# A change to a kernel

A Trainium2 kernel in raw Bass. Each change is traced through the code before it is run; then its result is given, and at the end why.

## The inputs

From the reference program:

~~~python
D_MODEL = 1024
BATCH = 1
SEQ = 256
DEPTH = 2
HEAD_DIM = 64
MOBA_HEADS = 8
MOBA_BLOCK = 256
MOBA_TOPK = 3
SB_HEADS = 8
MLA_HEADS = 8
MLA_Q_LORA = 256
MLA_KV_LORA = 128
MLA_NOPE = 64
MLA_ROPE = 32
MLA_V = 64
MLA_QK = MLA_NOPE + MLA_ROPE
ROPE_THETA = 500000.0
PARTIAL_ROT = HEAD_DIM // 4
Q_BLOCK = 128
D_FF = 2816
N_BRANCH = 3
BRANCH_W = 512
N_SUB = 3
EPS = 1e-6
MOBA_W = MOBA_HEADS * HEAD_DIM
SB_W = SB_HEADS * HEAD_DIM
SPLIT_1 = 3 * MOBA_W
SPLIT_2 = SPLIT_1 + 3 * SB_W
SPLIT_3 = SPLIT_2 + MLA_Q_LORA
SPLIT_4 = SPLIT_3 + MLA_KV_LORA
SPLIT_5 = SPLIT_4 + MLA_ROPE
N_IN = SPLIT_5 + N_BRANCH * D_MODEL
CHUNK = 64
N_MIXERS = 2
N_LAYERS_A = (DEPTH + 1) // 2
N_LAYERS_B = DEPTH // 2
A_HEADS = 8
A_HEAD_DIM = 64
A_V_DIM = 2 * A_HEAD_DIM
T5_BUCKETS = 32
T5_MAX_DIST = 1024
B_HEADS = 16
B_HEAD_DIM = D_MODEL // B_HEADS
LEFT_CHUNKS = 8
BAND = (LEFT_CHUNKS + 1) * CHUNK
MAX_REL = 256
N_EXPERTS = 16
N_GROUPS = 4
E_PER_GROUP = N_EXPERTS // N_GROUPS
TOPK_GROUPS = 1
def setup_inputs(seed=0):
    out = dict(first_inputs(seed))
    for name, value in second_inputs(seed + 1).items():
        if name != "x":
            out[name + "_2"] = value
    return out
def setup_inputs(seed=0):
    import zlib
    import numpy as np
    out = dict(_drawn_inputs(seed))
    spreads = {}
    factors = {'mla_q_norm': 3.23,
     'ada_b_2': 4.241,
     'norm_mix_g_2': 8.0,
     'norm_ffn_g_2': 3.979,
     't5_bias_2': 3.646,
     'a_q_gain_2': 8.0,
     'a_k_gain_2': 8.0,
     'a_lambda_2': 3.836,
     'a_subln_g_2': 8.0,
     'b_q_gain_2': 8.0,
     'b_k_gain_2': 8.0,
     'b_rel_bias_2': 8.0}
    for name, (base, spread) in spreads.items():
        noise = np.random.default_rng([zlib.crc32(name.encode()), seed]).standard_normal(out[name].shape)
        drawn = base * np.exp(spread * noise) if base else spread * noise
        out[name] = __import__('jax').numpy.asarray(drawn.astype(out[name].dtype))
    for name, factor in factors.items():
        out[name] = (out[name] * factor).astype(out[name].dtype)
    return out
~~~

## The kernel

This version passes the check below. Parts that the changes do not touch are left out, as marked.

~~~python
from contextlib import ExitStack
import math
import numpy as np
import concourse.bass as bass
from concourse import mybir
F32 = mybir.dt.float32
F32R = mybir.dt.float32r
ACT = mybir.ActivationFunctionType
ALU = mybir.AluOpType
AX = mybir.AxisListType.X
P = 128
S = 256
# ... lines 13 to 24 left out
EXP, EF = 16, 512
# ... lines 26 to 29 left out
BLK = 256
# ... lines 31 to 37 left out
MOE_BLOCKS = EXP * EF // BLK
# ... lines 39 to 58 left out
def make_plan():
# ... lines 60 to 69 left out
    for l in range(DEPTH):
        k = 3 * DEPTH + 2 * l
        which = "ab"[l]
# ... lines 73 to 76 left out
        steps += [("norm", k + 1), ("route", l), ("ffn", k + 1, MOE_BLOCKS, "moe"), ("resid", k + 1)]
    kinds = ("n", "u", "th", "tf", "hid", "req", "src", "x", "ev", "sc", "pr", "ov", "st", "mg", "sq", "mx", "hn")
# ... lines 79 to 81 left out
    for step in steps:
        plan.append((step, dict(at)))
        kind = step[0]
        uses = {
            "norm": dict(u=4, th=4, tf=4, req=1, src=1),
            "proj": dict(n=2 * step[1], ev=step[1]) if kind == "proj" else None,
            "rope_p": dict(src=1), "rope_m": dict(src=1), "mla_norm": dict(req=1, src=1),
            "mla_T": dict(u=2, th=2, tf=2), "mla_up": dict(n=2, ev=2),
            "qkT": dict(u=4 if "pairs" in step else 8),
            "stick": dict(sc=8, pr=8, ov=8, st=8),
            "merge": dict(n=18, u=6, th=6, mg=6), "out": dict(n=4, u=2, tf=2),
            "resid": dict(x=1, req=1 if step[1:] and isinstance(step[1], int) and step[1] < 6 else 0),
            "head_norm": dict(req=1, src=1, sq=2, hn=1), "out_norm": dict(req=1, src=1, sq=1),
            "diff": dict(sc=16, mx=16, pr=16, u=8, ov=8), "route": dict(u=2, th=1),
        }
        if kind == "ffn":
            nb = step[2]
            used = dict(n=3 * nb, u=nb + 2, th=nb, tf=2, hid=nb)
            if step[3]:
                used.update(u=MOE_TURNS, th=MOE_HIGHS)
# ... lines 102 to 104 left out
        elif kind == "backT":
            used = dict(u=4, th=4, tf=4) if step[1] == "subln" else dict(u=4, th=4)
# ... lines 107 to 112 left out
MOE_TURNS = 2 + 8 + 5 * EXP + MOE_BLOCKS
MOE_HIGHS = 4 * EXP + MOE_BLOCKS
def moe_gather_at(u0, e):
    return u0 if e == 0 else u0 + 6 + 7 * (e - 1)
def moe_scatter_at(u0, g):
    if g == 0:
        return u0 + 5
    if g >= MOE_BLOCKS - 3:
        return u0 + 11 + 7 * (EXP - 2) + g - (MOE_BLOCKS - 3)
# ... lines 122 to 125 left out
def build(nc, wstream, xin, const_in, vec_in, bgate_in, lam_in, rbias_in, t5_in, t5hot_in, rel_in, rw_in, out):
# ... lines 127 to 130 left out
    with ExitStack() as ctx:
# ... lines 132 to 194 left out
        tr_full = sem("tr_full")
        tr_free = sem("tr_free")
        th_ready = sem("th_ready")
# ... lines 198 to 309 left out
        def _(act):
# ... lines 311 to 338 left out
            def take_hi(b, rounds, dst, plain, width=512):
                for r in range(rounds):
                    if plain:
                        act.wait_ge(tr_full, b["u"] + r + 1)
# ... lines 343 to 348 left out
                    act.activation(d, src[:, 0:w], ACT.Copy).then_inc(th_ready, 1)
            def ffn(b, nb):
# ... lines 351 to 359 left out
                def turn_hi(g, u, i=0):
                    act.wait_ge(tr_full, u + 1 + 2 * i)
                    if not isinstance(i, int) or g >= 1:
                        act.wait_ge(pe_used, n0 + 3 * g + 1 - N_ADA + 1 + PARTS + STAGES * i)
                    act.activation(hid_hi, tr[:, u % 2, :], ACT.Copy).then_inc(th_ready, 1)
                def block_(g, i=0):
                    hi(n0 + 3 * g - 1, i)
                    silu(g - 1, i)
                    hi(n0 + 3 * g, i)
                    hi(n0 + 3 * g + 1, i)
                    turn_hi(g - 1, u_of(g - 1), i)
                def u_of(g):
                    return u0 + 2 + g
                for g in range(1, 1 + peeled):
                    block_(g)
                with act.Fori(0, turns) as i:
                    block_(1 + peeled, i)
                    block_(2 + peeled, i)
                silu(nb - 1)
                hi(n0 + 3 * nb - 1)
                turn_hi(nb - 1, u_of(nb - 1))
                ahead(n0 + 3 * nb)
            def moe(b, l):
                n0, g0 = b["n"], b["hid"]
                u0, th_u = b["u"] + 2 + 8, None
                def chunk_of(g):
                    return n0 if g == 0 else n0 + 3 * g - 1
                def silu(g, i=0):
                    act.wait_ge(pe_used, chunk_of(g) + 1 - N_ADA + 1 + PARTS + 12 * i)
                    if not isinstance(i, int) or g >= 2:
                        act.wait_ge(hid_ready, g0 + g - 1 + 4 * i)
                    act.activation(pair[:, 0, g % 2, :], gu[:, g % 2, 0:BLK], ACT.Silu).then_inc(sg_ready, 1)
                def turn_hi(g, u, i=0):
                    act.wait_ge(tr_full, u + 1 + 14 * i)
                    if not isinstance(i, int) or g >= 1:
                        act.wait_ge(pe_used, n0 + 3 * g + 1 - N_ADA + 1 + PARTS + 12 * i)
                    act.activation(hid_hi, tr[:, u % 2, :], ACT.Copy).then_inc(th_ready, 1)
                def gather_hi(e, u, i=0):
                    for r in range(4):
                        act.wait_ge(tr_full, u + r + 1 + 14 * i)
                        dst = hT_hi[:, 2 * r:2 * r + 2, (e % 2) * P:(e % 2 + 1) * P]
                        act.activation(dst, tr[:, (u + r) % 2, 0:2 * P].rearrange("p (k s) -> p k s", k=2),
                                       ACT.Copy).then_inc(th_ready, 1)
                def expert(e, i=0):
                    for g in (2 * e, 2 * e + 1):
                        if g:
                            hi(chunk_of(g), i, 2)
                            silu(g - 1, i)
                            hi(chunk_of(g) + 1, i, 2)
                            hi(chunk_of(g) + 2, i, 2)
                            turn_hi(g - 1, moe_scatter_at(u0, g - 1), i)
                    if not (isinstance(i, int) and e == EXP - 1):
                        gather_hi(e + 1, moe_gather_at(u0, e + 1), i)
                gather_hi(0, u0)
                expert(0)
                with act.Fori(0, (EXP - 2) // 2) as i:
                    expert(1, i)
                    expert(2, i)
                expert(EXP - 1)
                silu(MOE_BLOCKS - 1)
                hi(n0 + 3 * MOE_BLOCKS - 1)
                turn_hi(MOE_BLOCKS - 1, moe_scatter_at(u0, MOE_BLOCKS - 1))
                ahead(n0 + 3 * MOE_BLOCKS)
            def soft(b, heads):
                for a in range(heads):
                    act.wait_ge(m_ready, b["mx"] + a + 1)
                    s = (b["sc"] + a) % 2
                    for q, (lo, w) in enumerate(((0, 128), (128, 256))):
                        ins = act.activation(prob[:, s, lo:lo + w], prob[:, s, lo:lo + w], ACT.Exp,
                                             bias=nmax[:, s, q:q + 1], accum_out=rsum[:, s, q:q + 1])
                    ins.then_inc(p_ready, 1)
            ahead(N_ADA)
            for step, b in plan:
                kind = step[0]
                if kind == "norm":
                    k = step[1]
                    act.wait_ge(x_ready, k) if k else act.wait_ge(mod_ready, 1)
                    squares(b, [(x[:, t, :], D) for t in range(NT)])
                    take_hi(b, 4, hT_hi, False)
                elif kind == "ffn" and not step[3]:
                    ffn(b, step[2])
                elif kind == "ffn":
# ... lines 442 to 451 stand in the diff
                    for t in range(NT):
                        ins = act.activation(tok[:, 1, :], acc[:, 2 * t:2 * t + 2, :].rearrange("p a c -> p (a c)"),
                                             ACT.Square, scale=D ** -0.5, accum_out=ss[:, t:t + 1])
                        if t < NT - 1:
                            own(ins)
                    ins.then_inc(rs_req, 1)
                elif kind == "proj":
                    blocks = step[1]
                    def evac(j):
                        act.wait_ge(pe_used, b["n"] + 2 * j + 2 - N_ADA + PARTS)
                        w = 512 if j < 6 else PROJ_W - 6 * 512
                        act.activation(proj[:, :, 512 * j:512 * j + w], acc[:, 2 * (j % 2):2 * (j % 2) + 2, 0:w],
                                       ACT.Copy).then_inc(ev_ready, 1)
                    for j in range(blocks):
                        if j:
                            hi(b["n"] + 2 * j)
                            hi(b["n"] + 2 * j + 1)
                            evac(j - 1)
                    evac(blocks - 1)
                    ahead(b["n"] + 2 * blocks)
                elif kind == "soft":
                    soft(b, 16 if step[1] == "band" else 8)
                elif kind == "diff":
                    soft(b, 16)
                elif kind == "stick":
                    def soften(a):
                        act.wait_ge(s_free, b["sc"] + a + 1)
                        s = a % 2
                        own(act.activation(mixp_of(a), prob[:, s, :], ACT.Abs))
                        own(act.activation(mixp_of(a), mixp_of(a), ACT.Exp, scale=-1.0))
                        act.activation(mixp_of(a), mixp_of(a), ACT.Ln, bias=1.0).then_inc(soft_ready, 1)
                    def mixp_of(a):
                        return tok[:, a % 2, 0:384]
                    def weigh(a):
                        act.wait_ge(arg_ready, b["st"] + a + 1)
                        if a >= 2:
                            act.wait_ge(o_full, b["ov"] + a - 1)
                        act.activation(probT[:, a % 2, :], prob[:, a % 2, :], ACT.Exp).then_inc(p_ready, 1)
                    soften(0)
                    for a in range(NH):
                        if a + 1 < NH:
                            soften(a + 1)
                        weigh(a)
                elif kind == "mla_norm":
                    act.wait_ge(ev_ready, b["ev"])
                    c0 = 6 * 512
                    act.wait_ge(o_full, b["ov"])
                    squares(b, [(proj[:, t, c0 + o:c0 + o + w], w) for o, w in ((0, QL), (QL, KVL)) for t in range(NT)])
                elif kind == "mla_T":
                    take_hi(b, 2, yT_hi, False, (512, 256))
                elif kind == "mla_up":
                    n = b["n"]
                    q_out = acc[:].rearrange("p (t a) c -> p t (a c)", t=NT)
                    act.wait_ge(pe_used, n + 1 - N_ADA + PARTS)
                    act.activation(proj[:, :, MQ:MQ + NH * QK_C], q_out[:, :, 0:NH * QK_C], ACT.Copy).then_inc(ev_ready, 1)
                    act.wait_ge(pe_used, n + 2 - N_ADA + PARTS)
                    for t in range(NT):
                        kv = q_out[:, t, :].rearrange("p (h e) -> p h e", h=NH)
                        act.activation(proj[:, t, MK:MK + 768].rearrange("p (h e) -> p h e", h=NH)[:, :, 0:NOPE],
                                       kv[:, :, 0:NOPE], ACT.Copy)
                        for h in (0, 4):
                            v = proj[:, t, mla_value_col(h):mla_value_col(h) + 4 * HD]
                            ins = act.activation(v.rearrange("p (h e) -> p h e", h=4), kv[:, h:h + 4, NOPE:128], ACT.Copy)
                    ins.then_inc(ev_ready, 1)
                    ahead(n + 2)
                elif kind == "merge":
                    l = step[1]
                    def load_bias(j):
                        if j >= 2:
                            act.wait_ge(z_ready, b["mg"] + j - 1)
                        c = 512 * j
                        act.dma_start(tf[:, j % 2, :], bgate_in[l, c:c + 512].partition_broadcast(P)).then_inc(
                            bg_in[j % 2], 16)
                    act.wait_ge(tr_free, b["u"] + 2)
                    load_bias(0)
                    load_bias(1)
                    def sigmoid(j):
                        act.wait_ge(z_ready, b["mg"] + j + 1)
                        flat = pair[:].rearrange("p a t c -> p (a t c)")
                        act.activation(flat, flat, ACT.Sigmoid).then_inc(e_ready, 1)
                        if j + 2 < 6:
                            load_bias(j + 2)
                    for j in range(6):
# ... lines 535 to 540 left out
                        if j % 2 == 0:
                            for r in range(2):
                                u = b["u"] + j + r
                                act.wait_ge(tr_full, u + 1)
                                d = yT_hi[:, 2 * r:2 * r + 2, :].rearrange("p a s -> p (a s)")
                                act.activation(d, tr[:, u % 2, :], ACT.Copy).then_inc(th_ready, 1)
# ... lines 547 to 564 left out
                elif kind == "route":
                    act.wait_ge(tr_full, b["u"] + 1)
                    act.activation(rt[:, 0, :], tr[:, b["u"] % 2, 0:NT * EXP], ACT.Exp, scale=-1.0).then_inc(th_ready, 1)
        @block.vector
        def _(dve):
# ... lines 570 to 586 left out
            def take_lo(b, rounds, dst_hi, dst_lo, cols=None, width=(512, 512, 512, 512)):
                def rest(r):
                    dve.wait_ge(th_ready, b["th"] + r + 1)
                    w = width[r]
                    src = tf[:, (b["tf"] + r) % 2, 0:w] if cols else tr[:, (b["u"] + r) % 2, 0:w]
                    dve.tensor_tensor(flat(dst_lo[:, 2 * r:2 * r + w // S, :]), src,
                                      flat(dst_hi[:, 2 * r:2 * r + w // S, :]).bitcast(F32),
                                      ALU.subtract).then_inc(tr_free, 1)
                for r in range(rounds):
                    if cols:
                        dve.wait_ge(tr_full, b["u"] + r + 1)
# ... lines 598 to 608 left out
            def gate_row(b, k, u, between=None):
                dve.wait_ge(tr_free, u + 2)
# ... lines 611 to 615 left out
                for r in range(2):
                    dve.wait_ge(tr_full, u + r + 1)
                    dve.tensor_copy(tok[:, 0, r * 512:(r + 1) * 512], tr[:, (u + r) % 2, :]).then_inc(tr_free, 1)
            dve.nop().then_inc(tr_free, 2)
# ... lines 620 to 676 left out
            def ffn(b, k, nb, moe):
                peeled, turns = block_order(nb)
                n0, g0, th0, u0 = b["n"], b["hid"], b["th"], b["u"] + 2
# ... lines 680 to 691 left out
                def turn_lo(g, i=0):
                    dve.wait_ge(th_ready, th0 + g + 1 + 2 * i)
                    dve.tensor_tensor(hid_lo, tr[:, (u0 + g) % 2, :], hid_hi.bitcast(F32),
                                      ALU.subtract).then_inc(tr_free, 1)
# ... lines 696 to 711 left out
            def moe(b, k, l):
                n0, g0, th0 = b["n"], b["hid"], b["th"]
# ... lines 714 to 721 left out
                def th_at(g=None, e=None):
# ... lines 723 to 726 left out
                    if g >= MOE_BLOCKS - 3:
                        return th0 + 9 + 6 * (EXP - 2) + g - (MOE_BLOCKS - 3)
                    return th0 + 9 + 6 * ((g + 1) // 2 - 1) + (g + 1) % 2
                def gather_lo(e, i=0):
                    u = moe_gather_at(u0, e)
                    for r in range(4):
                        dve.wait_ge(th_ready, th_at(e=e) + r + 1 + 12 * i)
                        dst = hT_lo[:, 2 * r:2 * r + 2, (e % 2) * P:(e % 2 + 1) * P]
                        dve.tensor_copy(dst, tr[:, (u + r) % 2, 2 * P:4 * P].rearrange("p (k s) -> p k s", k=2)
                                        ).then_inc(tr_free, 1)
                    dve.wait_ge(tr_full, u + 5 + 14 * i)
                    dve.tensor_copy(pickT[:, e % 2, :], tr[:, (u + 4) % 2, 0:S]).then_inc(tr_free, 1)
                def hidden(g, i=0):
                    dve.wait_ge(sg_ready, g0 + g + 1 + 4 * i)
                    dve.tensor_tensor(pair[:, 1, g % 2, :], pair[:, 0, g % 2, :], gu[:, g % 2, BLK:2 * BLK],
                                      ALU.mult).then_inc(hid_ready, 1)
                def turn_lo(g, i=0):
                    dve.wait_ge(th_ready, th_at(g=g) + 1 + 12 * i)
                    dve.tensor_tensor(hid_lo, tr[:, moe_scatter_at(u0, g) % 2, :], hid_hi.bitcast(F32),
                                      ALU.subtract).then_inc(tr_free, 1)
                def expert(e, i=0):
                    for g in (2 * e, 2 * e + 1):
                        if g:
                            lo(n0 + 3 * g - 1, i, 2)
                            hidden(g - 1, i)
                            lo(n0 + 3 * g, i, 2)
                            if g % 2 and not (isinstance(i, int) and e == EXP - 1):
                                select(e + 1, i)
                            lo(n0 + 3 * g + 1, i, 2)
                            turn_lo(g - 1, i)
                    if not (isinstance(i, int) and e == EXP - 1):
                        gather_lo(e + 1, i)
                gate_row(b, k, b["u"])
                for r in range(8):
                    part, t, half = r // 4, r // 2 % 2, r % 2
                    u = b["u"] + 2 + r
                    dve.wait_ge(tr_full, u + 1)
                    dve.tensor_copy((h_hi, h_lo)[part][:, t, half * 512:(half + 1) * 512],
                                    tr[:, u % 2, :]).then_inc(tr_free, 1)
                select(0)
                gather_lo(0)
                expert(0)
                with dve.Fori(0, (EXP - 2) // 2) as i:
                    expert(1, i)
                    expert(2, i)
                expert(EXP - 1)
                hidden(MOE_BLOCKS - 1)
                lo(n0 + 3 * MOE_BLOCKS - 1)
                turn_lo(MOE_BLOCKS - 1)
                ahead(n0 + 3 * MOE_BLOCKS)
            def soft_max_in(b, a, mask, scale):
                s = a % 2
                dve.wait_ge(s_full, b["sc"] + a + 1)
                dve.scalar_tensor_tensor(prob[:, s, :], gu[:, s, 0:384], scale, cst(mask),
                                         ALU.mult, ALU.add).then_inc(s_free, 1)
                dve.wait_ge(s_free, b["sc"] + a + 1)
                dve.tensor_reduce(nmax[:, s, 0:1], prob[:, s, 0:128], AX, ALU.max, negate=True)
                dve.tensor_reduce(nmax[:, s, 1:2], prob[:, s, 128:384], AX, ALU.max, negate=True).then_inc(m_ready, 1)
            def turn_prob(b, h):
                dve.wait_ge(tr_full, b["u"] + h + 1)
                if h >= 2:
                    dve.wait_ge(o_full, b["ov"] + h - 1)
                dve.tensor_copy(probT[:, h % 2, :], tr[:, (b["u"] + h) % 2, 0:384]).then_inc(tr_free, 1)
            def rotate(x1, x2, cos, sin, w, o1=None, o2=None):
                shape = x1.shape[1:]
                def tmp(i):
                    v = rope_t[:, i, 0:w]
                    return v.rearrange("p (h f) -> p h f", h=shape[0]) if len(shape) == 2 else v
                dve.tensor_tensor(tmp(0), x1, cos, ALU.mult)
                dve.tensor_tensor(tmp(1), x2, sin, ALU.mult)
                dve.tensor_tensor(tmp(2), x1, sin, ALU.mult)
                own(dve.tensor_tensor(tmp(3), x2, cos, ALU.mult))
                dve.tensor_tensor(x1 if o1 is None else o1, tmp(0), tmp(1), ALU.subtract)
                own(dve.tensor_tensor(x2 if o2 is None else o2, tmp(2), tmp(3), ALU.add))
            for step, b in plan:
                kind = step[0]
                if kind == "norm":
                    k = step[1]
                    dve.wait_ge(rs_done, b["req"] + 1)
                    for t in range(NT):
                        ins = dve.tensor_scalar(tok[:, t, :], x[:, t, :], rs[:, t:t + 1], None, ALU.mult)
                    ins.then_inc(src_ready, 1)
                    take_lo(b, 4, hT_hi, hT_lo,
                            lambda c: (mod[:, 3 * k + 1, c:c + 1], mod[:, 3 * k, c:c + 1], ALU.add))
                elif kind == "ffn" and not step[3]:
                    ffn(b, step[1], step[2], False)
                elif kind == "ffn":
# ... lines 814 to 823 stand in the diff
                    k = step[1]
                    dve.wait_ge(tr_free, b["u"] + 2)
                    if k < 6:
                        dve.wait_ge(rs_done, b["req"] + 1)
                    else:
                        dve.wait_ge(pe_used, b["n"] - N_ADA + PARTS)
                    for t in range(NT):
                        a = flat(acc[:, 2 * t:2 * t + 2, :])
                        if k < 6:
                            own(dve.scalar_tensor_tensor(tok[:, 1, :], a, rs[:, t:t + 1], tok[:, 0, :],
                                                         ALU.mult, ALU.mult))
                        else:
                            own(dve.tensor_tensor(tok[:, 1, :], a, tok[:, 0, :], ALU.mult))
                        ins = dve.tensor_tensor(x[:, t, :], x[:, t, :], tok[:, 1, :], ALU.add)
                        if t < NT - 1:
                            own(ins)
                    ins.then_inc(x_ready, 1)
                elif kind == "proj":
                    for j in range(2, 2 * step[1]):
                        lo(b["n"] + j)
                elif kind == "rope_p":
                    dve.wait_ge(ev_ready, b["ev"])
                    half = ROT // 2
                    for t in range(NT):
                        heads = proj[:, t, 0:1024].rearrange("p (h e) -> p h e", e=HD)
                        c = CONST["cos_p"][0] + t * half
                        cos = const[:, c:c + half].unsqueeze(1).to_broadcast([P, 16, half])
                        c = CONST["sin_p"][0] + t * half
                        sin = const[:, c:c + half].unsqueeze(1).to_broadcast([P, 16, half])
                        rotate(heads[:, :, 0:half], heads[:, :, half:ROT], cos, sin, 16 * half)
                    dve.nop().then_inc(src_ready, 1)
                elif kind == "rope_m":
                    dve.wait_ge(ev_ready, b["ev"])
                    half = ROPE // 2
                    for t in range(NT):
                        c, s_ = CONST["cos_m"][0] + t * half, CONST["sin_m"][0] + t * half
                        kr = proj[:, t, PROJ_W - ROPE:PROJ_W]
                        rotate(kr[:, 0:half], kr[:, half:ROPE], const[:, c:c + half], const[:, s_:s_ + half], half)
                        cos = const[:, c:c + half].unsqueeze(1).to_broadcast([P, NH, half])
                        sin = const[:, s_:s_ + half].unsqueeze(1).to_broadcast([P, NH, half])
                        q = proj[:, t, MQ:MQ + 768].rearrange("p (h e) -> p h e", h=NH)
                        rotate(q[:, :, NOPE:NOPE + half], q[:, :, NOPE + half:QK_C], cos, sin, NH * half)
                        km = proj[:, t, MK:MK + 768].rearrange("p (h e) -> p h e", h=NH)
                        own(dve.tensor_copy(km[:, :, NOPE:QK_C], kr.unsqueeze(1).to_broadcast([P, NH, ROPE])))
                    dve.nop().then_inc(src_ready, 1)
                elif kind == "qkT":
                    rounds = 4 if step[1] == "pairs" else 8
                    rows = QK_C if step[1] == "mla" else P
                    for r in range(rounds):
                        u = b["u"] + r
                        dve.wait_ge(tr_full, u + 1)
                        dst, src = flat(qk[0:rows, 2 * r:2 * r + 2, :]), tr[0:rows, u % 2, :]
                        if step[1] != "wide":
                            dve.tensor_copy(dst, src).then_inc(tr_free, 1)
                        elif r < 4:
                            dve.tensor_scalar(dst, src, col(step[4] + "_q", 0), HD ** -0.5,
                                              ALU.mult, ALU.mult).then_inc(tr_free, 1)
                        else:
                            dve.tensor_scalar(dst, src, col(step[4] + "_k", 0), None, ALU.mult).then_inc(tr_free, 1)
                    if step[2] != 1536:
                        ahead(b["n"])
                elif kind == "soft":
                    which = step[1]
                    heads, mask, scale, out_col = {
                        "moba": (NH, "causal", HD ** -0.5, Y_COL[0]), "mla": (NH, "causal", QK_C ** -0.5, Y_COL[2]),
                        "band": (16, "chunked", 1.0, 0)}[which]
                    inv_at = {}
                    def emit_out(h):
                        s = h % 2
                        dve.wait_ge(o_full, b["ov"] + h + 1)
                        dve.wait_ge(dve_up, inv_at[h])
                        for q in range(NT):
                            ins = dve.tensor_scalar(proj[:, q, out_col + h * HD:out_col + (h + 1) * HD],
                                                    acc[:, s, q * P:q * P + HD], rinv[:, s, q:q + 1], None, ALU.mult)
                        ins.then_inc(o_free, 1)
                    soft_max_in(b, 0, mask, scale)
                    for h in range(heads):
                        if h + 1 < heads:
                            soft_max_in(b, h + 1, mask, scale)
                        turn_prob(b, h)
# ... lines 904 to 980 left out
                elif kind == "merge":
# ... lines 982 to 994 left out
                    for j in range(6):
# ... lines 996 to 1001 left out
                        if j % 2 == 0:
                            for r in range(2):
                                dve.wait_ge(th_ready, b["th"] + j + r + 1)
                                dve.tensor_tensor(flat(yT_lo[:, 2 * r:2 * r + 2, :]), tr[:, (b["u"] + j + r) % 2, :],
                                                  flat(yT_hi[:, 2 * r:2 * r + 2, :]).bitcast(F32),
                                                  ALU.subtract).then_inc(tr_free, 1)
# ... lines 1008 to 1047 left out
                elif kind == "route":
# ... lines 1049 to 1056 left out
                    dve.wait_ge(th_ready, b["th"] + 1)
                    dve.tensor_scalar(sc, sc, 1.0, None, ALU.add).then_inc(tr_free, 1)
                    dve.wait_ge(tr_free, b["u"] + 1 + 2)
# ... lines 1060 to 1097 left out
                    dve.wait_ge(tr_full, u + 1)
# ... lines 1099 to 1101 left out
                    dve.tensor_scalar(rank_f, rank_f, -1.0, None, ALU.add).then_inc(tr_free, 1)
                    dve.tensor_copy(fullest_i[:], fullest[:]).then_inc(count_ready, 1)
        @block.tensor
        def _(pe):
# ... lines 1106 to 1131 left out
            def turn(u, srcs, i=0, per=0):
                pe.wait_ge(tr_free, u + 1 + per * i)
# ... lines 1134 to 1136 left out
                ins.then_inc(tr_full, 1)
            def gate_row(b, u):
                for r in range(2):
                    pe.wait_ge(tf_ready, b["tf"] + r + 1)
                    pe.wait_ge(tr_free, u + r + 1)
                    pe.matmul(tr[:, (u + r) % 2, :], ones, tf[:, (b["tf"] + r) % 2, :], start=True,
                              stop=True).then_inc(tr_full, 1)
            def ffn(b, nb):
# ... lines 1145 to 1154 left out
                def down(n, g, first=False, last=False, i=0):
                    pe.wait_ge(tr_free, u0 + g + 1 + 2 + 2 * i)
# ... lines 1157 to 1163 left out
                pe.wait_ge(tr_free, b["u"] + 2)
# ... lines 1165 to 1174 left out
            def moe(b, l):
                n0, g0 = b["n"], b["hid"]
                u0 = b["u"] + 2 + 8
                def gather(e, i=0):
                    u = moe_gather_at(u0, e)
                    pe.wait_ge(pick_ready, l * EXP + e + 1 + 2 * i)
                    for r in range(4):
                        pe.wait_ge(tr_free, u + r + 1 + 14 * i)
# ... lines 1183 to 1188 left out
                        ins.then_inc(tr_full, 1)
                    turn(u + 4, [pickg[:, e % 2, t, :] for t in range(NT)], i, 14)
                def up(g, half, i=0):
                    e, n = g // 2, (n0 if g == 0 else n0 + 3 * g - 1) + half
                    if half == 0:
                        pe.wait_ge(tr_free, moe_gather_at(u0, e) + 4 + 1 + 2 + 14 * i)
                        if not isinstance(i, int) or g >= 2:
                            pe.wait_ge(hid_ready, g0 + g - 1 + 4 * i)
                    pe.wait_ge(chunk_ready, n + 1 + 12 * i)
                    slots = slice((e % 2) * P, (e % 2 + 1) * P)
                    for k in range(4):
                        c = slice(k * 512, (k + 1) * 512)
                        ins = mm3(gu[:, g % 2, :], hT_hi[:, 4 * half + k, slots], hT_lo[:, 4 * half + k, slots],
                                  w_hi[:, n % PARTS, c], w_lo[:, n % PARTS, c], half == 0 and k == 0, half == 1 and k == 3)
                    ins.then_inc(pe_used, 1)
                def scatter(g, i=0):
                    u = moe_scatter_at(u0, g)
                    pe.wait_ge(hid_ready, g0 + g + 1 + 4 * i)
                    pe.wait_ge(tr_free, u + 1 + 14 * i)
                    for k in range(2):
                        ins = pe.matmul(tr[:, u % 2, k * S:(k + 1) * S], pair[:, 1, g % 2, k * P:(k + 1) * P],
                                        pickT[:, (g // 2) % 2, :], start=True, stop=True)
                    ins.then_inc(tr_full, 1)
                def expert(e, i=0):
                    for g in (2 * e, 2 * e + 1):
                        up(g, 0, i)
                        if g:
                            scatter(g - 1, i)
                        up(g, 1, i)
                        if g % 2 and not (isinstance(i, int) and e == EXP - 1):
                            gather(e + 1, i)
                        if g:
                            down_after(g - 1, i)
                def down_after(g, i):
                    pe.wait_ge(tr_free, moe_scatter_at(u0, g) + 1 + 2 + 14 * i)
                    rows(n0 + 3 * g + 4, lambda k, t: tuple(v[:, (2 * k + t) * P:(2 * k + t + 1) * P] for v in (hid_hi, hid_lo)),
                         isinstance(i, int) and g == 0, False, i, 2)
                gate_row(b, b["u"])
                for r in range(8):
                    part, t, half = r // 4, r // 2 % 2, r % 2
                    src = (hT_hi, hT_lo)[part]
                    turn(b["u"] + 2 + r, [src[:, 4 * half + k, t * P:(t + 1) * P].bitcast(F32) for k in range(4)])
                gather(0)
                expert(0)
                with pe.Fori(0, (EXP - 2) // 2) as i:
                    expert(1, i)
                    expert(2, i)
                expert(EXP - 1)
                scatter(MOE_BLOCKS - 1)
                pe.wait_ge(tr_free, moe_scatter_at(u0, MOE_BLOCKS - 1) + 1 + 2)
                rows(n0 + 3 * MOE_BLOCKS - 1,
                     lambda k, t: tuple(v[:, (2 * k + t) * P:(2 * k + t + 1) * P] for v in (hid_hi, hid_lo)), False, True)
            def small_mm(dst, lhs, rhs, start=True, stop=True):
                return pe.matmul(dst, lhs, rhs, start=start, stop=stop, skip_group_check=True)
            def value_mm(b, h, pT, v, width):
                if h >= 2:
                    pe.wait_ge(o_free, b["ov"] + h - 1)
                o = acc[:, h % 2, :]
                small_mm(o[:, 0:width], pT[:, 0:128], v(0))
                small_mm(o[:, P:P + width], pT[:, 128:256], v(0), True, False)
                small_mm(o[:, P:P + width], pT[:, 256:384], v(1), False, True).then_inc(o_full, 1)
            pe.nop().then_inc(pe_used, PARTS)
            pe.nop().then_inc(ada_sum, 2)
            pe.wait_ge(ld, 16 * 8)
            pe.matmul(tr[0:8, 0, :], t5[:], t5hot, start=True, stop=True).then_inc(t5_mm, 1)
            with pe.Fori(0, NVEC // 6) as i:
                for q in range(6):
                    pe.wait_ge(chunk_ready, 24 * i + 4 * q + 4)
                    if q == 0:
                        pe.wait_ge(ada_out, i + 1)
                    for j in range(KT):
                        ins = pe.matmul(acc[:, 0, q * KT + j:q * KT + j + 1], tok[:, q % 2, j * P:(j + 1) * P],
                                        ones[:, 0:1], start=True, stop=True)
                    ins.then_inc(ada_sum, 1)
            pe.wait_ge(t5_sb, 1)
            for step, b in plan:
                kind = step[0]
                if kind == "norm":
                    pe.wait_ge(src_ready, b["src"] + 1)
                    for r in range(4):
                        turn(b["u"] + r, [tok[:, t, (2 * r + k) * P:(2 * r + k + 1) * P] for k in range(2) for t in range(NT)])
                elif kind == "ffn" and not step[3]:
                    ffn(b, step[2])
                elif kind == "ffn":
# ... lines 1273 to 1282 stand in the diff
                    for j in range(step[1]):
                        if j >= 2:
                            pe.wait_ge(ev_ready, b["ev"] + j - 1)
                        w = 512 if j < 6 else PROJ_W - 6 * 512
                        for half in range(2):
                            columns(b["n"] + 2 * j + half, lambda t: acc[:, 2 * (j % 2) + t, 0:w], 4 * half, 4,
                                    half == 0, half == 1, w)
                elif kind == "qkT":
                    pe.wait_ge(src_ready, b["src"])
                    pe.wait_ge(ev_ready, b["ev"])
                    _, how, q0, k0, _ = step
                    w = QK_C if how == "mla" else P
                    nq = 4 if how == "pairs" else 8
                    cols = [q0 + w * j for j in range(nq)] + [k0 + w * j for j in range(nq)]
                    for r in range(nq):
                        turn(b["u"] + r, [proj[:, t, c:c + w] for c in cols[2 * r:2 * r + 2] for t in range(NT)])
                elif kind in ("soft", "diff", "stick"):
                    which = step[1] if kind == "soft" else kind
                    heads = {"band": 16, "diff": 16}.get(which, NH)
                    nq = 4 if which in ("moba", "stick") else 8
                    def head(a):
                        if which == "mla":
                            return qk[0:QK_C, a, :], qk[0:QK_C, nq + a, :]
                        p = slice(HD * (a % 2), HD * (a % 2) + HD)
                        return qk[p, a // 2, :], qk[p, nq + a // 2, :]
                    def scores(a):
                        q, k = head(a)
                        s = gu[:, a % 2, :]
                        biased = which in ("band", "diff")
                        if a == 0:
                            pe.wait_ge(tr_free, b["u"] + 2)
                        if a >= 2:
                            pe.wait_ge(s_free, b["sc"] + a - 1)
                        if which == "band" or (which == "diff" and a % 2 == 0):
                            h = a if which == "band" else a // 2
                            before = (4 if which == "band" else 0) + h // 2 + 1
                            pe.wait_ge(bias_ld[h % 2], 32 * before)
                        for qt, (o, w) in enumerate(((0, 128), (128, 256))):
                            ins = small_mm(s[:, o:o + w], q[:, qt * P:(qt + 1) * P], k[:, 0:w], True, not biased)
                            if biased:
                                h = a if which == "band" else a // 2
                                ins = small_mm(s[:, o:o + w], flip, bias_in[:, h % 2, o:o + w], False, True)
                        ins.then_inc(s_full, 1)
                    def scores_T(a):
                        q, k = head(a)
                        s = gu[:, a % 2, :]
                        if a == 0:
                            pe.wait_ge(tr_free, b["u"] + 2)
                        if a >= 2:
                            pe.wait_ge(s_free, b["sc"] + a - 1)
                        small_mm(s[:, 0:256], k[:, 0:P], q[:, 0:S])
                        small_mm(s[:, 256:384], k[:, P:S], q[:, P:S]).then_inc(s_full, 1)
                    def values(c0, width):
                        return lambda h: (lambda kt: proj[:, kt, c0 + h * width:c0 + (h + 1) * width])
                    if which == "stick":
                        v = values(2560, HD)
                        def suffix(a):
                            sp = tok[:, a % 2, 0:384]
                            c = acc[:, 2 + a % 2, :]
                            pe.wait_ge(sp_ready, b["st"] + a + 1)
                            if a >= 2:
                                pe.wait_ge(arg_ready, b["st"] + a - 1)
                            small_mm(c[:, 256:384], tri, sp[:, 256:384])
                            small_mm(c[:, 0:256], tri, sp[:, 0:256], True, False)
                            small_mm(c[:, 128:256], ones, sp[:, 256:384], False, True).then_inc(c_full, 1)
                        def stick_out(a):
                            pe.wait_ge(p_ready, b["pr"] + a + 1)
                            value_mm(b, a, probT[:, a % 2, :], v(a), HD)
                        scores_T(0)
                        for a in range(NH):
                            if a + 1 < NH:
                                scores_T(a + 1)
                            suffix(a)
                            if a:
                                stick_out(a - 1)
                        stick_out(NH - 1)
                    else:
                        v = {"moba": values(1024, HD), "mla": lambda h: (lambda kt: proj[:, kt, mla_value_col(h):mla_value_col(h) + HD]), "band": values(2048, HD),
                             "diff": values(2048, 128)}[which]
                        width = 128 if which == "diff" else HD
                        def finish(h):
# ... lines 1364 to 1371 left out
                            pe.wait_ge(tr_free, b["u"] + h + 1 + 2)
# ... lines 1373 to 1392 left out
                elif kind == "mla_up":
                    n = b["n"]
                    pe.wait_ge(tr_free, b["u"] + 2)
# ... lines 1396 to 1415 left out
                elif kind == "merge":
                    pe.wait_ge(o_free, b["ov"])
                    for j in range(6):
# ... lines 1419 to 1429 left out
                        pe.wait_ge(tr_free, b["u"] + 2 * (j // 2 + 1) + 2)
# ... lines 1431 to 1438 left out
                elif kind == "out":
                    pe.wait_ge(tr_free, b["u"] + 2)
# ... lines 1441 to 1445 left out
                elif kind == "route":
                    pe.wait_ge(rw_ready, 1)
                    pe.wait_ge(tr_free, b["u"] + 2)
# ... lines 1449 to 1453 left out
                    ins.then_inc(tr_full, 1)
                    l = step[1]
                    pe.wait_ge(sent_ready, l + 1)
                    pe.wait_ge(tr_free, b["u"] + 2)
# ... lines 1458 to 1463 left out
                    ins.then_inc(tr_full, 1)
# ... lines 1465 to 1542 left out
    for l, which in enumerate("ab"):
# ... lines 1544 to 1587 left out
~~~

## The check

Each version is built for the chip and then run in the instruction-level simulator with its race detector on. The run must end, and the outputs must be finite and agree with the reference within bounds. A version can fail by a data race, a semaphore race, a deadlock, NaN or inf, wrong values, a read of memory that it has not written, or a refusal by the build. The simulator fills memory that was never written with NaN and refuses most reads of bytes that still belong to an earlier tile. The race detector takes semaphore waits and drains, with what follows from them, as order. Queue order serves between TensorE's matmuls and transposes, except in the row-tile case below; on another engine it does not order a compute instruction's write after an earlier compute instruction's read, whatever the distance. It also counts as data races, when nothing orders them, two engines on one PSUM bank and 32-partition quadrant, reads included; two matmuls from different row tiles of one tiling mode into one bank and quadrant; and two Pool instructions in which different Q7 cores both read or both write the same 16 partitions, the cores being counted from each operand's start partition. A wait on an engine's compute instruction covers its earlier compute instructions. Most reads of SBUF or PSUM bytes last written under another tensor's name are refused, padding included.

## Change 1, to the kernel above

~~~diff
--- before.py
+++ after.py
@@ -442,10 +442,11 @@
                     l = (step[1] - 3 * DEPTH) // 2
                     act.wait_ge(count_ready, l + 1)
                     most = act.value_load(fullest_i[0:1, 0:1], min_val=0, max_val=S)
-                    with act.If(most <= P):
+                    with act.If(most <= 0):
                         moe(b, l)
                     with act.Else():
                         ffn(b, step[2])
+                        act.wait_ge(th_ready, b["th"] + MOE_BLOCKS)
                         act.nop().then_inc(th_ready, MOE_HIGHS - MOE_BLOCKS)
                 elif kind == "resid" and step[1] < 6:
                     act.wait_ge(pe_used, b["n"] - N_ADA + PARTS)
@@ -814,10 +815,11 @@
                     l = (step[1] - 3 * DEPTH) // 2
                     dve.wait_ge(count_ready, l + 1)
                     most = dve.value_load(fullest_i[0:1, 0:1], min_val=0, max_val=S)
-                    with dve.If(most <= P):
+                    with dve.If(most <= 0):
                         moe(b, step[1], l)
                     with dve.Else():
                         ffn(b, step[1], step[2], True)
+                        dve.wait_ge(tr_free, b["u"] + 2 + 2 + MOE_BLOCKS)
                         dve.nop().then_inc(tr_free, MOE_TURNS - MOE_BLOCKS - 2)
                         dve.nop().then_inc(pick_ready, EXP)
                 elif kind == "resid":
@@ -1273,10 +1275,11 @@
                     l = (step[1] - 3 * DEPTH) // 2
                     pe.wait_ge(count_ready, l + 1)
                     most = pe.value_load(fullest_i[0:1, 0:1], min_val=0, max_val=S)
-                    with pe.If(most <= P):
+                    with pe.If(most <= 0):
                         moe(b, l)
                     with pe.Else():
                         ffn(b, step[2])
+                        pe.wait_ge(tr_full, b["u"] + 2 + MOE_BLOCKS)
                         pe.nop().then_inc(tr_full, MOE_TURNS - MOE_BLOCKS - 2)
                 elif kind == "proj":
                     pe.wait_ge(tr_free, b["u"] + 2)
~~~

### Trace

1. Hunks in order.
- ACT: the `If` bound goes from `P` to 0; the `Else` gains `act.wait_ge(th_ready, b["th"] + MOE_BLOCKS)` before its nop. Semaphore `th_ready`.
- DVE: same bound; the `Else` gains `dve.wait_ge(tr_free, b["u"] + 2 + 2 + MOE_BLOCKS)` before nops on `tr_free` and `pick_ready`.
- PE: same bound; the `Else` gains `pe.wait_ge(tr_full, b["u"] + 2 + MOE_BLOCKS)` before its nop.
No shape, buffer or bank is altered.

2. Branch. All three engines load `fullest_i[0:1, 0:1]` after `count_ready` reaches l+1, with range 0 to 256. Any expert holding a token makes `most` at least 1, so `most <= 0` is false and `ffn` runs. Could the engines disagree? They read one value with one bound, and each has the new bound, so they take the same side. Whether another engine also branches is in left-out lines.

3. Constants. `MOE_BLOCKS` = 16*512/256 = 32. `MOE_HIGHS` = 64+32 = 96. `MOE_TURNS` = 2+8+80+32 = 122.

4. ACT hunk. Could the new wait sit above what `ffn` produces? `turn_hi` increments `th_ready` once per block: `block_(g)` does g-1 for g = 1..31, and the tail does block 31, which is 32 if the peeled blocks plus twice the turns make 31. The value is th+32, exactly the wait. The nop adds 64, giving th+96, the planned total. DVE's last `turn_lo` waits th+31+1 = th+32, met by the 32nd activation and never by the nop, which now follows it.

5. DVE hunk. On entry `tr_free` is u+2, from the initial nop of 2. `gate_row` adds 2 and `turn_lo` adds 32, giving u+36. The wait is u+2+2+32 = u+36, so it is met. The nop adds 122-32-2 = 88, giving u+124. The next step's base is u+122, and `resid` waits base+2 = u+124: equal. PE's last `down` wait is `u0 + g + 1 + 2` with u0 = u+2 as DVE's `ffn` defines it: g=31 gives u+36, met by the last subtraction. The middle case g=15 gives u+20 = u+2+2+16, also exact.

6. PE hunk. The nop adds 88 and reaches u+122. ACT's last `turn_hi` uses u0+2+31 and waits one more; with ACT's base equal to b["u"] that is u+34, the last transpose itself. ACT's definition of u0 is left out, but the count of 34 fits the plan constant.

7. Is the nop itself an unsafe increment? The Trainium skill's page on PSUM says a nop increment may fire while an earlier engine instruction is in flight. Here each nop stands behind a wait on the same semaphore at the full count of that engine's instructions, so it cannot supply an increment meant for one of them. That question closes.

8. `pick_ready` gains 16 by nop. The only printed wait is in PE's `gather`, inside `moe`, which is not taken in either layer. No waiter can be misled.

9. Slots afterwards. 34 real turns stand for 122; both are even, and later code picks `tr` by plan number. Could a later transpose overwrite a half still being read? `turn` needs `tr_free`, whose 88 extra arrive only after DVE's last subtraction at u+36. ACT's read of that half is ordered before it through `th_ready`. Closed.

10. Operands inside dense `ffn`. `hid_hi` is overwritten only after `pe_used` covers the preceding down product; `hid_lo` follows through `th_ready`. The hidden count is 32 and the chunk count 96 on both sides, so `hid_ready`, `sg_ready` and `pe_used` agree with the plan. `resid` for k >= 6 waits for `tr_free` and `pe_used` before reading `acc`.

11. Values. The dense side runs all 256 tokens through every expert; its gating by `moe=True` on DVE is in left-out lines. That is the residual risk, since the inputs may formerly have taken the other side.

12. Weighing. No wait exceeds its supply, and no printed increment can meet the wrong wait. The riskiest new event is the bulk `tr_free` increment, closed by the u+36 wait in front of it. The forecast is a pass, with doubt left for the unprinted gating code and other engines.

Verdict before the run: it passes the check (chance of passing: 71 in 100).

### Result

The version passed the check.

## Why change 1 passed

A near version failed with a semaphore race:

~~~text
SemaphoreRace: DVE (I-5451) waits for semaphore $111 th_ready >= 137, which can be met by Activation (I-1945) (incremented it to 137) and also by Activation (I-1952) (incremented it to 201): on hardware the wait may pass after either.
~~~

From that version to this one:

~~~diff
--- before.py
+++ after.py
@@ -447,4 +447,5 @@
                     with act.Else():
                         ffn(b, step[2])
+                        act.wait_ge(th_ready, b["th"] + MOE_BLOCKS)
                         act.nop().then_inc(th_ready, MOE_HIGHS - MOE_BLOCKS)
                 elif kind == "resid" and step[1] < 6:
@@ -819,4 +820,5 @@
                     with dve.Else():
                         ffn(b, step[1], step[2], True)
+                        dve.wait_ge(tr_free, b["u"] + 2 + 2 + MOE_BLOCKS)
                         dve.nop().then_inc(tr_free, MOE_TURNS - MOE_BLOCKS - 2)
                         dve.nop().then_inc(pick_ready, EXP)
@@ -1278,4 +1280,5 @@
                     with pe.Else():
                         ffn(b, step[2])
+                        pe.wait_ge(tr_full, b["u"] + 2 + MOE_BLOCKS)
                         pe.nop().then_inc(tr_full, MOE_TURNS - MOE_BLOCKS - 2)
                 elif kind == "proj":
~~~

The place reported in the near version is the jump that pads `th_ready` to the plan's total. In the `Else`, the last increment of `th_ready` in `ffn` is on the activation of `turn_hi(nb - 1, ...)`, and after `ffn` `act.nop().then_inc(th_ready, MOE_HIGHS - MOE_BLOCKS)` adds 96-32 = 64. The Trainium skill's page on PSUM gives the rule: a nop's increment waits only for dispatch of earlier instructions, not their completion.

The near version's message fits: 201-137 = 64, so the second increment is likely this nop and the first the last activation. The waiting DVE instruction is likely the last `turn_lo`, which waits `th0 + g + 1` = th0+32, so th0 is 105. Had the nop fired early, `hid_lo` could have been computed from an unfinished `hid_hi`.

`act.wait_ge(th_ready, b["th"] + MOE_BLOCKS)` holds the nop until 137, which only the 32nd activation can supply. The waits on `tr_free` (b["u"]+36) and `tr_full` (b["u"]+34) do the same before their jumps of 88; each of them removed alone is not run. That the message shows the padding nop also indicates that `Else` ran with `most <= 0` in force, since that bound is common to both versions.

On a chip. No chip run of this version is shown, and a pass in the simulator leaves that open.

The trace in hindsight. The forecast was right, and steps 4 to 6 decided it: for the padding nops on `th_ready`, `tr_free` and `tr_full`, the target semaphore was traced to the full count first. The recounts hold: 32 and 96, 36 and 124, 34 and 122, jumps of 64 and 88.

Step 7 is false in "each nop stands behind a wait on the same semaphore": three of the four nops do. `dve.nop().then_inc(pick_ready, EXP)` stands behind the `tr_free` wait; step 8 covers it separately, through the only printed waiter being in `moe`.

Step 4 assumed the block split makes 31, step 6 ACT's base, step 2 the makeup of `fullest_i`, and step 11 the gating; those lines are left out. The pass settles the values and the gating for the tested inputs.

To carry over. Where a nop pads a semaphore past the increments of the same engine's compute instructions, check that the nop is ordered after those increments or after the waits that count them. A wait at their full count on that semaphore before the nop is one way; recount that value from the loops.
